# Later placement of the modulation reductions on the tensor engine, folded into the shared weight-tile routine

A Trainium2 kernel in raw Bass, reviewed for correctness before it was run.

## The reference

~~~python
import math
import jax
import jax.numpy as jnp
from jax import lax
import numpy as np
D_MODEL = 1024
BATCH = 1
SEQ = 256
DEPTH = 4
GRID_W = 64
CTX_LEN = 256
N_MIXERS = 3
Q_BLOCK = 128
ROPE_THETA = 10000.0
EPS = 1e-6
NEG_INF = -1e30
CONV_WIDTH = 3
N_MOD = 6
A_HEADS = 8
A_KV_HEADS = 2
A_HEAD_DIM = D_MODEL // A_HEADS
FILTER_BANDS = 16
FILTER_EMB_DIM = 1 + 2 * FILTER_BANDS
FILTER_WIDTH = 64
FILTER_SIN_FREQ = 1.0
DECAY_TARGET = 1e-2
DECAY_FAST_PCT = 0.3
DECAY_SLOW_PCT = 1.5
C_HEADS = 16
C_KV_HEADS = 2
C_HEAD_DIM = D_MODEL // C_HEADS
WINDOW = 128
D_FF = 2816
N_A = (DEPTH + 2) // 3
N_B = (DEPTH + 1) // 3
N_C = DEPTH // 3
kernel_name = "hybrid_interleaved_dit_ctx_prefix"
def _rmsnorm(x, g):
    xf = x.astype(jnp.float32)
    y = xf * lax.rsqrt(jnp.mean(xf * xf, axis=-1, keepdims=True) + EPS)
    return (y * g.astype(jnp.float32)).astype(x.dtype)
def _modulate(x, shift, scale):
    return x * (1.0 + scale) + shift
def _dwconv(u, w, b):
    half = CONV_WIDTH // 2
    l = u.shape[1]
    up = jnp.pad(u, ((0, 0), (half, half), (0, 0)))
    out = b
    for j in range(CONV_WIDTH):
        out = out + up[:, j:j + l] * w[j]
    return out
def _axial_rope(seq_len, head_dim):
    rows = seq_len // GRID_W
    row = jnp.repeat(jnp.arange(rows), GRID_W).astype(jnp.float32)
    col = jnp.tile(jnp.arange(GRID_W), rows).astype(jnp.float32)
    axis_dim = head_dim // 2
    inv = jnp.power(ROPE_THETA, -jnp.arange(0, axis_dim, 2, dtype=jnp.float32) / axis_dim)
    ang = jnp.concatenate([row[:, None] * inv[None], col[:, None] * inv[None]], axis=-1)
    return jnp.cos(ang), jnp.sin(ang)
def _rope(x, cos, sin):
    half = x.shape[-1] // 2
    shape = (cos.shape[0],) + (1,) * (x.ndim - 3) + (half,)
    cos = cos.reshape(shape).astype(x.dtype)
    sin = sin.reshape(shape).astype(x.dtype)
    x1, x2 = x[..., :half], x[..., half:]
    return jnp.concatenate([x1 * cos - x2 * sin, x1 * sin + x2 * cos], axis=-1)
def _project(h, w, bias, n_heads, n_kv, head_dim, with_q):
    q_cols = n_heads * head_dim
    if not with_q:
        w = w[:, q_cols:]
        bias = None if bias is None else bias[q_cols:]
    out = h @ w
    if bias is not None:
        out = out + bias
    bsz, l, _ = h.shape
    q = None
    if with_q:
        q = out[..., :q_cols].reshape(bsz, l, n_kv, n_heads // n_kv, head_dim)
        out = out[..., q_cols:]
    k, v = jnp.split(out, 2, axis=-1)
    return q, k.reshape(bsz, l, n_kv, head_dim), v.reshape(bsz, l, n_kv, head_dim)
def _dense_block_attention(q, k, v, scale):
    b, l, nkv, g, dh = q.shape
    nb = l // Q_BLOCK
    qb = jnp.moveaxis(q.reshape(b, nb, Q_BLOCK, nkv, g, dh), 1, 0)
    def one_block(qi):
        s = jnp.einsum('bqkgd,bskd->bkgqs', qi, k).astype(jnp.float32) * scale
        p = jax.nn.softmax(s, axis=-1).astype(v.dtype)
        return jnp.einsum('bkgqs,bskd->bqkgd', p, v)
    ob = lax.map(one_block, qb)
    return jnp.moveaxis(ob, 0, 1).reshape(b, l, nkv, g, dh)
def _sink_attention(q, k, v, sink_logit, scale):
    s = jnp.einsum('bqkgd,bskd->bkgqs', q, k).astype(jnp.float32) * scale
    s0 = jnp.broadcast_to(sink_logit[None, :, :, None, None], s.shape[:-1] + (1,))
    p = jax.nn.softmax(jnp.concatenate([s0, s], axis=-1), axis=-1)[..., 1:].astype(v.dtype)
    return jnp.einsum('bkgqs,bskd->bqkgd', p, v)
def _window_attention(q, k, v, kc, vc, sink_logit, scale):
    b, l, nkv, g, dh = q.shape
    nb = l // Q_BLOCK
    n_ctx = kc.shape[1]
    def band(t):
        tp = jnp.pad(t, ((0, 0), (Q_BLOCK, Q_BLOCK), (0, 0), (0, 0))).reshape(b, nb + 2, Q_BLOCK, nkv, dh)
        return jnp.concatenate([tp[:, :-2], tp[:, 1:-1], tp[:, 2:]], axis=2)
    kb, vb = band(k), band(v)
    qb = q.reshape(b, nb, Q_BLOCK, nkv, g, dh)
    offs = jnp.arange(3 * Q_BLOCK)[None, :] - Q_BLOCK
    rel = offs - jnp.arange(Q_BLOCK)[:, None]
    key_pos = jnp.arange(nb)[:, None] * Q_BLOCK + offs
    valid = (jnp.abs(rel) <= WINDOW)[None] & ((key_pos >= 0) & (key_pos < l))[:, None, :]
    def one_block(args):
        qi, ki, vi, mi = args
        s_loc = jnp.einsum('bqkgd,bskd->bkgqs', qi, ki).astype(jnp.float32) * scale
        s_loc = jnp.where(mi, s_loc, NEG_INF)
        s_ctx = jnp.einsum('bqkgd,bskd->bkgqs', qi, kc).astype(jnp.float32) * scale
        s0 = jnp.broadcast_to(sink_logit[None, :, :, None, None], s_ctx.shape[:-1] + (1,))
        p = jax.nn.softmax(jnp.concatenate([s0, s_ctx, s_loc], axis=-1), axis=-1).astype(v.dtype)
        return (jnp.einsum('bkgqs,bskd->bqkgd', p[..., 1:1 + n_ctx], vc)
                + jnp.einsum('bkgqs,bskd->bqkgd', p[..., 1 + n_ctx:], vi))
    ob = lax.map(one_block, (jnp.moveaxis(qb, 1, 0), jnp.moveaxis(kb, 1, 0), jnp.moveaxis(vb, 1, 0), valid))
    return jnp.moveaxis(ob, 0, 1).reshape(b, l, nkv, g, dh)
def _mixer_a(h_lat, h_ctx, w_qkv, q_gain, k_gain, w_out, cos, sin, need_ctx):
    scale = A_HEAD_DIM ** -0.5
    b, l, _ = h_lat.shape
    q, k, v = _project(h_lat, w_qkv, None, A_HEADS, A_KV_HEADS, A_HEAD_DIM, True)
    q = _rope(_rmsnorm(q, q_gain), cos, sin)
    k = _rope(_rmsnorm(k, k_gain), cos, sin)
    qc, kc, vc = _project(h_ctx, w_qkv, None, A_HEADS, A_KV_HEADS, A_HEAD_DIM, need_ctx)
    kc = _rmsnorm(kc, k_gain)
    k_all = jnp.concatenate([kc, k], axis=1)
    v_all = jnp.concatenate([vc, v], axis=1)
    o_lat = _dense_block_attention(q, k_all, v_all, scale).reshape(b, l, A_HEADS * A_HEAD_DIM) @ w_out
    o_ctx = None
    if need_ctx:
        oc = _dense_block_attention(_rmsnorm(qc, q_gain), kc, vc, scale)
        o_ctx = oc.reshape(b, h_ctx.shape[1], A_HEADS * A_HEAD_DIM) @ w_out
    return o_lat, o_ctx
def _hyena_filter(seq_len, w1, b1, w2, b2, w3, b3, w4):
    t = jnp.linspace(0.0, 1.0, seq_len, dtype=jnp.float32)[:, None]
    omega = (2.0 * math.pi / seq_len) * jnp.arange(seq_len, dtype=jnp.float32)
    bands = jnp.linspace(1e-4, FILTER_BANDS - 1, FILTER_BANDS, dtype=jnp.float32)
    ang = omega[:, None] * bands[None, :]
    z = jnp.concatenate([t, jnp.cos(ang), -jnp.sin(ang)], axis=-1)
    f = jnp.sin(FILTER_SIN_FREQ * (z @ w1 + b1))
    f = jnp.sin(FILTER_SIN_FREQ * (f @ w2 + b2))
    f = jnp.sin(FILTER_SIN_FREQ * (f @ w3 + b3))
    f = (f @ w4).astype(jnp.float32)
    rates = jnp.abs(jnp.linspace(math.log(DECAY_TARGET) / DECAY_FAST_PCT,
                                 math.log(DECAY_TARGET) / DECAY_SLOW_PCT, D_MODEL, dtype=jnp.float32))
    decay = jnp.exp(-t * rates[None, :])
    return f[:, :D_MODEL] * decay, f[:, D_MODEL:] * decay
def _bidir_long_conv(u, h_fwd, h_bwd, skip):
    l = u.shape[1]
    n = 2 * l
    filt = jnp.concatenate([h_fwd, jnp.zeros_like(h_fwd[:1]), h_bwd[:0:-1]], axis=0)
    uf = jnp.fft.rfft(u.astype(jnp.float32), n=n, axis=1)
    ff = jnp.fft.rfft(filt, n=n, axis=0)
    y = jnp.fft.irfft(uf * ff[None], n=n, axis=1)[:, :l]
    return (y + u.astype(jnp.float32) * skip.astype(jnp.float32)).astype(u.dtype)
def _hyena_mixer(h, w_in, b_in, conv_w, conv_b, f_w1, f_b1, f_w2, f_b2, f_w3, f_b3, f_w4, skip, w_out, b_out):
    u = _dwconv(h @ w_in + b_in, conv_w, conv_b)
    x0, x1, v = jnp.split(u, 3, axis=-1)
    h_fwd, h_bwd = _hyena_filter(h.shape[1], f_w1, f_b1, f_w2, f_b2, f_w3, f_b3, f_w4)
    v = _bidir_long_conv(v * x1, h_fwd, h_bwd, skip)
    return (v * x0) @ w_out + b_out
def _mixer_c(h_lat, h_ctx, w_qkv, b_qkv, sink, w_out, b_out, cos, sin, need_ctx):
    scale = C_HEAD_DIM ** -0.5
    b, l, _ = h_lat.shape
    q, k, v = _project(h_lat, w_qkv, b_qkv, C_HEADS, C_KV_HEADS, C_HEAD_DIM, True)
    q, k = _rope(q, cos, sin), _rope(k, cos, sin)
    qc, kc, vc = _project(h_ctx, w_qkv, b_qkv, C_HEADS, C_KV_HEADS, C_HEAD_DIM, need_ctx)
    sink_logit = sink.reshape(C_KV_HEADS, C_HEADS // C_KV_HEADS).astype(jnp.float32)
    o = _window_attention(q, k, v, kc, vc, sink_logit, scale)
    o_lat = o.reshape(b, l, C_HEADS * C_HEAD_DIM) @ w_out + b_out
    o_ctx = None
    if need_ctx:
        oc = _sink_attention(qc, kc, vc, sink_logit, scale)
        o_ctx = oc.reshape(b, h_ctx.shape[1], C_HEADS * C_HEAD_DIM) @ w_out + b_out
    return o_lat, o_ctx
def _conv_ffn(h, w_up, conv_w, conv_b, w_down):
    gate, up = jnp.split(h @ w_up, 2, axis=-1)
    return (jax.nn.silu(_dwconv(gate, conv_w, conv_b)) * up) @ w_down
def setup_inputs(seed: int = 0) -> dict:
    key = jax.random.key(seed)
    ks = iter(jax.random.split(key, 40))
    def nrm(shape, scale=1.0):
        return jax.random.normal(next(ks), shape, jnp.float32) * scale
    d = D_MODEL
    a_cols = (A_HEADS + 2 * A_KV_HEADS) * A_HEAD_DIM
    c_cols = (C_HEADS + 2 * C_KV_HEADS) * C_HEAD_DIM
    return {
        'x': nrm((BATCH, SEQ, d)),
        'c': nrm((BATCH, d)),
        'ctx': nrm((BATCH, CTX_LEN, d)),
        'c_ctx': nrm((d,)),
        'mod_w': nrm((DEPTH, d, N_MOD * d), d ** -0.5),
        'mod_b': nrm((DEPTH, N_MOD * d), 0.02),
        'norm_g': 1.0 + nrm((DEPTH, 4, d), 0.05),
        'ffn_w_up': nrm((DEPTH, d, 2 * D_FF), d ** -0.5),
        'ffn_conv_w': nrm((DEPTH, CONV_WIDTH, D_FF), CONV_WIDTH ** -0.5),
        'ffn_conv_b': nrm((DEPTH, D_FF), 0.02),
        'ffn_w_down': nrm((DEPTH, D_FF, d), D_FF ** -0.5),
        'a_w_qkv': nrm((N_A, d, a_cols), d ** -0.5),
        'a_q_gain': 1.0 + nrm((N_A, A_HEAD_DIM), 0.05),
        'a_k_gain': 1.0 + nrm((N_A, A_HEAD_DIM), 0.05),
        'a_w_out': nrm((N_A, A_HEADS * A_HEAD_DIM, d), (A_HEADS * A_HEAD_DIM) ** -0.5),
        'b_w_in': nrm((N_B, d, 3 * d), d ** -0.5),
        'b_b_in': nrm((N_B, 3 * d), 0.02),
        'b_conv_w': nrm((N_B, CONV_WIDTH, 3 * d), CONV_WIDTH ** -0.5),
        'b_conv_b': nrm((N_B, 3 * d), 0.02),
        'b_f_w1': nrm((N_B, FILTER_EMB_DIM, FILTER_WIDTH), FILTER_EMB_DIM ** -0.5),
        'b_f_b1': nrm((N_B, FILTER_WIDTH), 0.1),
        'b_f_w2': nrm((N_B, FILTER_WIDTH, FILTER_WIDTH), FILTER_WIDTH ** -0.5),
        'b_f_b2': nrm((N_B, FILTER_WIDTH), 0.1),
        'b_f_w3': nrm((N_B, FILTER_WIDTH, FILTER_WIDTH), FILTER_WIDTH ** -0.5),
        'b_f_b3': nrm((N_B, FILTER_WIDTH), 0.1),
        'b_f_w4': nrm((N_B, FILTER_WIDTH, 2 * d), FILTER_WIDTH ** -0.5),
        'b_skip': nrm((N_B, d)),
        'b_w_out': nrm((N_B, d, d), d ** -0.5),
        'b_b_out': nrm((N_B, d), 0.02),
        'c_w_qkv': nrm((N_C, d, c_cols), d ** -0.5),
        'c_b_qkv': nrm((N_C, c_cols), 0.02),
        'c_sink': nrm((N_C, C_HEADS)),
        'c_w_out': nrm((N_C, C_HEADS * C_HEAD_DIM, d), (C_HEADS * C_HEAD_DIM) ** -0.5),
        'c_b_out': nrm((N_C, d), 0.02),
    }
def reference(x, c, ctx, c_ctx, mod_w, mod_b, norm_g, ffn_w_up, ffn_conv_w, ffn_conv_b, ffn_w_down,
              a_w_qkv, a_q_gain, a_k_gain, a_w_out,
              b_w_in, b_b_in, b_conv_w, b_conv_b, b_f_w1, b_f_b1, b_f_w2, b_f_b2, b_f_w3, b_f_b3, b_f_w4,
              b_skip, b_w_out, b_b_out,
              c_w_qkv, c_b_qkv, c_sink, c_w_out, c_b_out):
    seq_len = x.shape[1]
    cos_a, sin_a = _axial_rope(seq_len, A_HEAD_DIM)
    cos_c, sin_c = _axial_rope(seq_len, C_HEAD_DIM)
    s_lat = jax.nn.silu(c)
    s_ctx = jax.nn.silu(c_ctx)
    h_lat, h_ctx = x, ctx
    for i in range(DEPTH):
        need_ctx = i < DEPTH - 1
        kind, j = i % N_MIXERS, i // N_MIXERS
        g = norm_g[i]
        m_lat = jnp.split((s_lat @ mod_w[i] + mod_b[i])[:, None, :], N_MOD, axis=-1)
        m_ctx = jnp.split(s_ctx @ mod_w[i] + mod_b[i], N_MOD, axis=-1)
        u_lat = _modulate(_rmsnorm(h_lat, g[0]), m_lat[0], m_lat[1])
        if kind == 0:
            u_ctx = _modulate(_rmsnorm(h_ctx, g[0]), m_ctx[0], m_ctx[1])
            o_lat, o_ctx = _mixer_a(u_lat, u_ctx, a_w_qkv[j], a_q_gain[j], a_k_gain[j], a_w_out[j],
                                    cos_a, sin_a, need_ctx)
        elif kind == 1:
            hy = (b_w_in[j], b_b_in[j], b_conv_w[j], b_conv_b[j], b_f_w1[j], b_f_b1[j], b_f_w2[j], b_f_b2[j],
                  b_f_w3[j], b_f_b3[j], b_f_w4[j], b_skip[j], b_w_out[j], b_b_out[j])
            o_lat = _hyena_mixer(u_lat, *hy)
            o_ctx = None
            if need_ctx:
                u_ctx = _modulate(_rmsnorm(h_ctx, g[0]), m_ctx[0], m_ctx[1])
                o_ctx = _hyena_mixer(u_ctx, *hy)
        else:
            u_ctx = _modulate(_rmsnorm(h_ctx, g[0]), m_ctx[0], m_ctx[1])
            o_lat, o_ctx = _mixer_c(u_lat, u_ctx, c_w_qkv[j], c_b_qkv[j], c_sink[j], c_w_out[j], c_b_out[j],
                                    cos_c, sin_c, need_ctx)
        ffn = (ffn_w_up[i], ffn_conv_w[i], ffn_conv_b[i], ffn_w_down[i])
        h_lat = h_lat + m_lat[2] * _rmsnorm(o_lat, g[1])
        f_lat = _conv_ffn(_modulate(_rmsnorm(h_lat, g[2]), m_lat[3], m_lat[4]), *ffn)
        h_lat = h_lat + m_lat[5] * _rmsnorm(f_lat, g[3])
        if need_ctx:
            h_ctx = h_ctx + m_ctx[2] * _rmsnorm(o_ctx, g[1])
            f_ctx = _conv_ffn(_modulate(_rmsnorm(h_ctx, g[2]), m_ctx[3], m_ctx[4]), *ffn)
            h_ctx = h_ctx + m_ctx[5] * _rmsnorm(f_ctx, g[3])
    return h_lat
_drawn_inputs = setup_inputs
def setup_inputs(seed=0):
    import zlib
    import numpy as np
    out = dict(_drawn_inputs(seed))
    spreads = {}
    factors = {'ffn_conv_b': 4.547,
     'a_q_gain': 4.871,
     'a_k_gain': 4.345,
     'b_b_in': 3.776,
     'b_conv_b': 4.085,
     'b_b_out': 23.629,
     'c_b_qkv': 4.864,
     'c_sink': 8.0,
     'c_b_out': 4.963}
    for name, (base, spread) in spreads.items():
        noise = np.random.default_rng([zlib.crc32(name.encode()), seed]).standard_normal(out[name].shape)
        drawn = base * np.exp(spread * noise) if base else spread * noise
        out[name] = jnp.asarray(drawn.astype(out[name].dtype))
    for name, factor in factors.items():
        out[name] = (out[name] * factor).astype(out[name].dtype)
    return out
~~~

## The kernel before

This version passed the check below.

Parts that the change does not touch are left out, as marked.

~~~python
import math
from contextlib import ExitStack
import numpy as np
import concourse.bass as bass
from concourse import mybir
F32 = mybir.dt.float32
F32R = mybir.dt.float32r
ALU = mybir.AluOpType
ACT = mybir.ActivationFunctionType
AX = mybir.AxisListType
P = 128
D = 1024
KT = D // P
SEQ = 256
CTX = 256
TOK = SEQ + CTX
DEPTH = 4
GRID_W = 64
DFF = 2816
FM = DFF // P
EPS = 1e-6
TW = 256
A_HEADS, A_KV, A_DH = 8, 2, 128
C_HEADS, C_KV, C_DH = 16, 2, 64
FEMB, FW = 33, 64
NMOD = 6
MB = NMOD * D // TW
NFREQ = 2 * SEQ
KIND = [i % 3 for i in range(DEPTH)]
ROWS = [("norm_g", DEPTH * 4 * KT), ("ffn_conv_w", DEPTH * 3 * FM), ("ffn_conv_b", DEPTH * FM),
# ... lines 31 to 38 left out
NPAR = -(-_n // P)
TILES = []
FIRST = {}
for _i in range(DEPTH):
# ... lines 43 to 55 left out
    FIRST["up", _i] = len(TILES)
    for _t in range(FM // 2):
        TILES += [("ffn_w_up", _i, 0, KT, TW * _t, TW), ("ffn_w_up", _i, 0, KT, DFF + TW * _t, TW)]
    FIRST["down", _i] = len(TILES)
    for _t in range(4):
        TILES += [("ffn_w_down", _i, r, min(8, FM - r), TW * _t, TW) for r in range(0, FM, 8)]
NT = len(TILES)
def constants():
# ... lines 64 to 121 left out
def build(nc, a, out):
    es = ExitStack()
    with es:
        def sem(name):
            return es.enter_context(nc.semaphore(name))
        slab_words = 54400
        es.enter_context(nc.sbuf_tensor("slab", [P, slab_words + 8], F32))
# ... lines 129 to 137 left out
        H = place("h", [P, KT, TOK])
        U_AT = cur[0]
        UH = place("u_hi", [P, KT, TOK], F32R)
        UL = place("u_lo", [P, KT, TOK], F32R)
        M0 = cur[0]
        MH = place("mid_hi", [P, FM, TOK], F32R)
        ML = place("mid_lo", [P, FM, TOK], F32R)
        M_END = cur[0]
        RAW = place("w_raw", [P, 2, KT * TW])
        WH = place("w_hi", [P, 2, KT * TW], F32R)
        WL = place("w_lo", [P, 2, KT * TW], F32R)
        SQ_AT = cur[0]
        SQ = place("squares", [P, 2, TOK])
        CV = place("conv", [P, 2, TOK])
        MR = place("mod_raw", [P, 2, 4, TW])
        MA_AT = cur[0]
        MA = place("mod_acc", [P, 2, 2, TW])
# ... lines 155 to 165 left out
        OF = place("o_mlp", [P, KT, TOK], at=U_AT)
# ... lines 167 to 186 left out
        YS, VX, IF = region(("y_spec", [P, 2, 4, 512], 4 * (16 * TOK + 5 * D + 12 * P)),
                            ("x1v_tok", [P, 2, 2, 512], None), ("idft", [P, 4, SEQ], None))
        FA = place("f_act", [P, 2, SEQ], at=SQ_AT)
        FT = place("f_arg", [P, 2, SEQ], at=SQ_AT + 8 * SEQ)
        VC = place("v_conv", [P, 2, TOK], at=MA_AT)
# ... lines 192 to 195 left out
        lo4 = es.enter_context(nc.psum_tensor("lo4", [P, 4, 512], F32))
        stat = es.enter_context(nc.psum_tensor("stat", [P, 512], F32))
        modp = es.enter_context(nc.psum_tensor("modp", [P, 512], F32))
        hi2 = es.enter_context(nc.psum_tensor("hi2", [P, 2, 512], F32))
# ... lines 200 to 212 left out
        on_dve, on_pool, h_ready = sem("on_dve"), sem("on_pool"), sem("h_ready")
        hn_dve, hn_pool, uf_ready, uh_ready, u_ready = (sem("hn_dve"), sem("hn_pool"), sem("uf_ready"),
                                                        sem("uh_ready"), sem("u_ready"))
        o_ready = sem("o_ready")
        tap0, tap1, conv_done, silu_done = sem("tap0"), sem("tap1"), sem("conv_done"), sem("silu_done")
        mf_ready, mh_ready, ml_ready = sem("mf_ready"), sem("mh_ready"), sem("ml_ready")
        out_turned, out_copied, out_stored = sem("out_turned"), sem("out_copied"), sem("out_stored")
        q_evac, q_sq, q_turned, q_root, q_cos, q_roped = (sem("q_evac"), sem("q_sq"), sem("q_turned"), sem("q_root"),
# ... lines 221 to 233 left out
        NL = [TOK if i < DEPTH - 1 else SEQ for i in range(DEPTH)]
        def col(name, r, n=1):
            return par[:, ROW0[name] + r:ROW0[name] + r + n]
        ATT = [i for i in range(DEPTH) if KIND[i] != 1]
        EV = {i: 12 if KIND[i] == 0 else 10 for i in ATT}
        HEADS = {i: A_HEADS if KIND[i] == 0 else C_HEADS for i in ATT}
        VCH = {i: 2 if KIND[i] == 0 else 1 for i in ATT}
# ... lines 241 to 244 left out
        def norms_ahead(i):
            return 10 * len([j for j in ATT if j < i and KIND[j] == 0])
        PAIRS = []
        for i in range(DEPTH):
            PAIRS += [("in", i, t) for t in range(12 if KIND[i] == 1 else 6)]
            PAIRS += [("out", i, t) for t in range(4)]
            PAIRS += [("up", i, t) for t in range(FM)]
            PAIRS += [("down", i, t) for t in range(4)]
        PAIR0 = {(ph, i): q for q, (ph, i, t) in enumerate(PAIRS) if t == 0}
        def released(q):
            ph, i, t = PAIRS[q]
            if ph == "in" and KIND[i] == 0:
                return q_evac, ahead(EV, i) + 2 * t + 2
            if ph == "in" and KIND[i] == 2:
                return q_evac, ahead(EV, i) + (2 * t + 2 if t < 4 else t + 5)
            if ph == "in":
# ... lines 261 to 263 left out
            if ph == "down":
                return o_ready, (2 * i + 1) * KT + 2 * t + 2
            return (conv_done, i * FM + t + 2) if t % 2 == 0 else (mf_ready, i * FM + t + 1)
        def mods_at(n):
            for i in range(DEPTH - 1):
                k = 2 * MB * (i + 1)
# ... lines 270 to 274 left out
                    return [k + 24 + 2 * (n - FIRST["down", i]), k + 25 + 2 * (n - FIRST["down", i])]
            return []
        block = es.enter_context(nc.Block())
        @block.sync
        def _(sp):
            sp.wait_ge(rows_clear, 1)
            for name, k in ROWS:
                src = a[name]
                flat = src.rearrange({1: "(r q) -> r q", 2: "a (r q) -> (a r) q",
                                      3: "a b (r q) -> (a b r) q"}[len(src.shape)], q=P)
                r = 0
                while r < k:
                    g = ROW0[name] + r
                    m = min(k - r, P - g % P)
                    sp.dma_start(PR[g % P:g % P + m, g // P, :], flat[r:r + m, :]).then_inc(rows_in, 16)
                    r += m
            sp.dma_start(ident_t[:, :], a["k_ident"]).then_inc(const_in, 16)
            def raw(n):
                if n >= NT:
                    return
                name, j, r0, nr, c0, w = TILES[n]
                if n >= 2:
                    sp.wait_ge(lo_ready, n - 1)
                src = a[name][j, r0 * P:(r0 + nr) * P, c0:c0 + w].rearrange("(k p) n -> p k n", p=P)
                sp.dma_start(RAW[:, n % 2, 0:nr * w].rearrange("p (k n) -> p k n", n=w),
                             src).then_inc(raw_in[n % 2], 16)
            def mod(k):
                layer, r = divmod(k, 2 * MB)
                if k >= 2:
                    sp.wait_ge(mod_step, 8 * (k - 1))
                src = a["mod_w"][layer, (r % 2) * 4 * P:(r % 2) * 4 * P + 4 * P, (r // 2) * TW:(r // 2) * TW + TW]
                sp.dma_start(MR[:, k % 2, :, :], src.rearrange("(k p) n -> p k n", p=P)).then_inc(mod_in[k % 2], 16)
            mod(0)
            mod(1)
            for t in range(4):
                src = a["x"] if t < 2 else a["ctx"]
                sp.dma_start(XR[:, t, :], src[0, (t % 2) * P:(t % 2) * P + P, :]).then_inc(x_in, 16)
            sp.dma_start(RC[:, 0:2 * TOK + P], a["k_rope_a"]).then_inc(start_in, 16)
            sp.dma_start(sinkb[:, :], a["c_sink"].broadcast_to([P, C_HEADS])).then_inc(start_in, 16)
            raw(0)
            raw(1)
            for k in range(2, 2 * MB + 2):
                mod(k)
            raw(2)
            raw(3)
            k = 2 * MB + 2
            for n in range(NT):
                raw(n + 4)
                for _m in mods_at(n):
                    if k < 2 * MB * DEPTH:
                        mod(k)
                        k += 1
            for t in range(2):
                sp.wait_ge(out_copied, 2 * t + 2)
                sp.dma_start(out[0, t * P:t * P + P, :], XR[:, t, :]).then_inc(out_stored, 16)
            sp.wait_ge(out_stored, 32)
        @block.tensor
        def _(pe):
            mm = nc.tensor.matmul
            def reduce_mod(k):
                layer, r = divmod(k, 2 * MB)
                if r == 0 and layer > 0:
                    pe.wait_ge(mod_final, layer)
                pe.wait_ge(mod_step, 8 * (k + 1))
                for v in range(2):
                    for cc in range(2):
                        at = v * NMOD * KT + (r // 2) * 2 + cc
                        last = mm(modp[:, at:at + 1], MA[:, k % 2, v, cc * P:(cc + 1) * P], ones[:, 0:1],
                                  start=(r % 2 == 0 and v == 0 and cc == 0), stop=(r % 2 == 1), skip_group_check=True)
                last.then_inc(mod_reduced, 1)
            def tile(n, q, N, hi, lo, first, last, kt0=0, arrive=None, mid=None):
                nr, w = TILES[n][3], TILES[n][5]
                b0 = 2 * (q % 2)
                if first and q >= 2:
                    pe.wait_ge(*released(q - 2))
                pe.wait_ge(lo_ready, n + 1)
                h3 = WH[:, n % 2, 0:nr * w].rearrange("p (k n) -> p k n", n=w)
                l3 = WL[:, n % 2, 0:nr * w].rearrange("p (k n) -> p k n", n=w)
                for k in range(nr):
                    if arrive:
                        arrive(kt0 + k)
                    for m in range(w // P):
                        o = bank[b0 + m][:, 0:N]
                        c = slice(m * P, (m + 1) * P)
                        x, y = hi[:, kt0 + k, 0:N], lo[:, kt0 + k, 0:N]
                        mm(o, h3[:, k, c], x, start=(first and k == 0), stop=False)
                        mm(o, h3[:, k, c], y, start=False, stop=False)
                        ins = mm(o, l3[:, k, c], x, start=False, stop=(last and k == nr - 1))
                    if mid and k == nr // 2 - 1:
                        mid()
                ins.then_inc(tile_done, 1)
            def stat_chunk(seq, c, N):
                s = seq * KT + c
                if c == 0 and seq > 0:
                    pe.wait_ge(root_ready, seq)
                pe.wait_ge(sq_ready, s + 1)
                mm(bank[4][:, 0:N], ones[:, :], SQ[:, s % 2, 0:N], start=(c == 0), stop=(c == KT - 1)).then_inc(stat_step, 1)
            pe.wait_ge(const_in, 16)
            pe.wait_ge(rows_in, 16 * N_ROW_DMAS)
            for t in range(NPAR):
                last = nc.tensor.transpose(bank[6 + t // 4][:, (t % 4) * P:(t % 4 + 1) * P], PR[:, t, :], ident)
            last.then_inc(par_turned, 1)
            pe.wait_ge(x_in, 64)
            for c in range(KT):
                if c >= 4:
                    pe.wait_ge(h_loaded, c - 3)
                for t in range(4):
                    last = nc.tensor.transpose(bank[c % 4][:, t * P:(t + 1) * P], XR[:, t, c * P:(c + 1) * P], ident)
                last.then_inc(x_turned, 1)
            pe.wait_ge(consts_set, 1)
            for k in range(2 * MB):
                reduce_mod(k)
            def turn_q(i, r):
                g = turns_ahead(i) + r
                N = NL[i] if r < 8 else TOK
                if r >= 2:
                    pe.wait_ge(q_roped, g - 1)
                if r == 0:
                    pe.wait_ge(mod_final, i + 1)
                    pe.wait_ge(*((tab_in, TAB_AT[i]) if i else (start_in, 32)))
                if KIND[i] == 0:
                    pe.wait_ge(q_evac, ahead(EV, i) + r + 1)
                    mm(bank[4 + r % 2][:, 0:N], ones[:, :], SQ[:, r % 2, 0:N], start=True, stop=True)
                    mm(bank[6 + r % 2][:, 0:N], rope_mat(0), QK[:, r, 0:N], start=True, stop=True).then_inc(q_turned, 1)
                elif r < 8:
                    pe.wait_ge(q_evac, ahead(EV, i) + r + 1)
                    mm(bank[6 + r % 2][:, 0:N], rope_mat(0), QK[:, r, 0:N], start=True, stop=True).then_inc(q_turned, 1)
                else:
                    pe.wait_ge(q_evac, ahead(EV, i) + 9)
                    mm(bank[4 + r % 2], rope_mat(1 + 2 * (r - 8)), QK[:, 8, :], start=True, stop=True)
                    mm(bank[6 + r % 2], rope_mat(2 + 2 * (r - 8)), QK[:, 8, :], start=True, stop=True).then_inc(q_turned, 1)
            def turn_v(i, j):
                pe.wait_ge(q_evac, ahead(EV, i) + EV[i] - VCH[i] + j + 1)
                pe.wait_ge(q_roped, turns_ahead(i) + 9 + j)
                src = QK[:, EV[i] - VCH[i] + j, :]
                for t in range(4):
                    last = nc.tensor.transpose(bank[4 + j][:, t * P:(t + 1) * P], src[:, t * P:(t + 1) * P], ident)
                last.then_inc(v_turned, 1)
            def attention(i):
                G, A = ahead(HEADS, i), KIND[i] == 0
                ctx = NL[i] == TOK
                part = A_HEADS // A_KV if A else C_HEADS // C_KV
                def scores(h):
                    g = G + h
                    if h == 0:
                        pe.wait_ge(q_roped, turns_ahead(i) + 10)
                        pe.wait_ge(v_ready, ahead(VCH, i) + VCH[i])
                    else:
                        pe.wait_ge(s_exp, g)
                    if A:
                        q, k = QK[:, h, :], QK[:, 8 + h // part, :]
                    else:
                        ps = slice(64 * (h % 2), 64 * (h % 2) + 64)
                        q, k = QK[ps, h // 2, :], KD[ps, h // part, :]
                    for b in range(2):
                        last = mm(bank[6 + b], q[:, b * P:(b + 1) * P], k[:, 0:TOK], start=True, stop=True)
                    if ctx:
                        for b in range(2):
                            last = mm(bank[4][:, b * CTX:(b + 1) * CTX], q[:, SEQ + b * P:SEQ + (b + 1) * P],
                                      k[:, SEQ:TOK], start=True, stop=True)
                    last.then_inc(s_ready, 1)
                def turn(h):
# ... lines 437 to 513 left out
                        pe.wait_ge(z_conv, 3 * KT)
                        pe.wait_ge(root_ready, 3)
                    else:
                        pe.wait_ge(c_vt_act, w)
                        pe.wait_ge(c_vt_dve, w)
                    for tt in range(2):
                        for c in range(4):
                            last = nc.tensor.transpose(bank[4 + tt][:, c * P:(c + 1) * P],
                                                       XV[:, 4 * hf + c, st * SEQ + tt * P:st * SEQ + (tt + 1) * P], ident)
                    last.then_inc(c_turned, 1)
                def forward(w):
                    pe.wait_ge(c_vt_act, w + 1)
                    pe.wait_ge(c_vt_dve, w + 1)
                    if w == 0:
                        pe.wait_ge(*released(PAIR0["out", 1] - 1))
                    else:
                        pe.wait_ge(c_prod, 8 * w)
                    for j in range(4):
                        for tt in range(2):
                            last = mm(bank[j], DF[:, tt, j * P:(j + 1) * P], VX[:, w % 2, tt, :],
                                      start=(tt == 0), stop=(tt == 1))
                    last.then_inc(c_fwd, 1)
                def inverse(w):
                    pe.wait_ge(c_y, 4 * (w + 1))
                    if w == 0:
                        pe.wait_ge(tab_in, TAB_AT[1] + 16)
                        pe.wait_ge(f_sev, 10)
                    else:
                        pe.wait_ge(c_skip, 4 * w)
                    for c in range(4):
                        for j in range(4):
                            last = mm(bank[6 + c // 2][:, (c % 2) * SEQ:(c % 2 + 1) * SEQ], YS[:, w % 2, j, c * P:(c + 1) * P],
                                      IF[:, j, :], start=(j == 0), stop=(j == 3))
                    last.then_inc(c_inv, 1)
                turn(0)
                forward(0)
                turn(1)
                for w in range(4):
                    if w < 3:
                        forward(w + 1)
                    inverse(w)
                    if w < 2:
                        turn(w + 2)
            for i in range(DEPTH):
                N = NL[i]
                for c in range(KT):
                    stat_chunk(4 * i, c, TOK)
                n0, q0 = FIRST["in", i], PAIR0["in", i]
                if KIND[i] == 1:
                    for t in range(12):
                        tile(n0 + t, q0 + t, TOK, UH, UL, True, True,
                             arrive=(lambda k, b=2 * i * KT: pe.wait_ge(u_ready, b + k + 1)) if t == 0 else None)
                        filter_stage(t)
                    long_conv()
                    arrive = lambda k: pe.wait_ge(c_lo, 8 * (k // 4 + 1))
                else:
                    for t in range(6):
                        nt = TOK if t >= 4 else N
                        tile(n0 + t, q0 + t, nt, UH, UL, True, True,
                             arrive=(lambda k, b=2 * i * KT: pe.wait_ge(u_ready, b + k + 1)) if t == 0 else None)
                        if t > 0:
                            turn_q(i, 2 * t - 2)
                            turn_q(i, 2 * t - 1)
                    for j in range(VCH[i]):
                        turn_v(i, j)
                    attention(i)
                    G, per = ahead(HEADS, i), HEADS[i] // KT
                    arrive = lambda k, G=G, per=per: pe.wait_ge(ao_lo, G + per * (k + 1))
                n0, q0 = FIRST["out", i], PAIR0["out", i]
                for t in range(4):
                    before = [k for k in mods_at(n0 + t - 1)] if t else []
                    for k in before:
                        reduce_mod(k)
                    tile(n0 + t, q0 + t, N, UH, UL, True, True, arrive=arrive if t == 0 else None)
                    if t > 0:
                        stat_chunk(4 * i + 1, 2 * t - 2, N)
                        stat_chunk(4 * i + 1, 2 * t - 1, N)
                stat_chunk(4 * i + 1, 6, N)
                stat_chunk(4 * i + 1, 7, N)
                for c in range(KT):
                    stat_chunk(4 * i + 2, c, N)
                n0, q0 = FIRST["up", i], PAIR0["up", i]
                for t in range(FM):
                    ks = mods_at(n0 + t - 1) if t else []
                    tile(n0 + t, q0 + t, N, UH, UL, True, True,
                         arrive=(lambda k, b=(2 * i + 1) * KT: pe.wait_ge(u_ready, b + k + 1)) if t == 0 else None,
                         mid=(lambda ks=ks: [reduce_mod(k) for k in ks]))
                n0, q0 = FIRST["down", i], PAIR0["down", i]
                for t in range(12):
                    pair, third = divmod(t, 3)
                    n = n0 + t
                    ks = mods_at(n - 1)[-1:]
                    tile(n, q0 + pair, N, MH, ML, third == 0, third == 2, kt0=8 * third,
                         arrive=(lambda k, b=i * FM: pe.wait_ge(ml_ready, b + k + 1)) if pair == 0 else None,
                         mid=(lambda ks=ks: [reduce_mod(k) for k in ks]))
                    for k in mods_at(n)[:-1]:
                        reduce_mod(k)
                    if third == 0 and pair > 0:
                        stat_chunk(4 * i + 3, 2 * pair - 2, N)
                        stat_chunk(4 * i + 3, 2 * pair - 1, N)
                for k in mods_at(n0 + 11)[-1:]:
                    reduce_mod(k)
                stat_chunk(4 * i + 3, 6, N)
                stat_chunk(4 * i + 3, 7, N)
            for x in range(4):
                t, g = divmod(x, 2)
                for c in range(4):
                    if t == 0:
                        pe.wait_ge(h_ready, (2 * DEPTH - 1) * KT + 4 * g + c + 1)
                    last = nc.tensor.transpose(bank[x][:, c * P:(c + 1) * P], H[:, 4 * g + c, t * P:(t + 1) * P], ident)
                last.then_inc(out_turned, 1)
        @block.scalar
        def _(act):
            f = nc.scalar.activation
            def hi(n):
                if n >= NT:
                    return
                words = TILES[n][3] * TILES[n][5]
                act.wait_ge(raw_in[n % 2], 16 * (n // 2 + 1))
                if n >= 2:
                    act.wait_ge(tile_done, n - 1)
                f(WH[:, n % 2, 0:words], RAW[:, n % 2, 0:words], ACT.Copy).then_inc(hi_ready, 1)
            def square(seq, c, src, N, **kw):
                s = seq * KT + c
                if s >= 2:
                    act.wait_ge(stat_step, s - 1)
                f(SQ[:, s % 2, 0:N], src, ACT.Square, **kw).then_inc(sq_ready, 1)
            def root(seq, dst, N):
                act.wait_ge(stat_step, KT * (seq + 1))
                f(dst[:, 0:N], bank[4][:, 0:N], ACT.Sqrt, scale=1.0 / D, bias=eps[:, :]).then_inc(root_ready, 1)
            def pre_norm(i, w, N):
                seq, k = 4 * i + 2 * w, 2 * i + w
                for c in range(KT):
                    if k == 0:
                        act.wait_ge(h_loaded, c + 1)
                    else:
                        act.wait_ge(h_ready, (k - 1) * KT + c + 1)
                    square(seq, c, H[:, c, 0:N], N)
                root(seq, R2, N)
                for c in range(KT):
                    act.wait_ge(uf_ready, k * KT + c + 1)
                    f(UH[:, c, 0:N], TC[:, c, 0:N], ACT.Copy).then_inc(uh_ready, 1)
            def o_chunks(seq, t, q, dst, N, bias):
                for m in range(2):
                    c = 2 * t + m
                    src = bank[2 * (q % 2) + m][:, 0:N]
                    if bias:
                        square(seq, c, src, N, bias=col(bias, c))
                        f(dst[:, c, 0:N], src, ACT.Identity, bias=col(bias, c)).then_inc(o_ready, 1)
                    else:
                        square(seq, c, src, N)
                        f(dst[:, c, 0:N], src, ACT.Copy).then_inc(o_ready, 1)
            act.wait_ge(par_ready, 2)
            act.wait_ge(consts_set, 1)
            f(S2[:, 0, :], col("c", 0, KT), ACT.Silu)
            f(S2[:, 1, :], col("c_ctx", 0, KT), ACT.Silu).then_inc(silu_ready, 1)
            for c in range(KT):
                act.wait_ge(x_turned, c + 1)
                f(H[:, c, :], bank[c % 4], ACT.Copy).then_inc(h_loaded, 1)
            hi(0)
            hi(1)
            def attention_in(i):
                n0, q0, A = FIRST["in", i], PAIR0["in", i], KIND[i] == 0
                E = ahead(EV, i)
                def q_roots(t):
                    for r in (2 * t, 2 * t + 1):
                        g, gn = turns_ahead(i) + r, norms_ahead(i) + r
                        N = NL[i] if r < 8 else TOK
                        act.wait_ge(q_turned, g + 1)
                        if r >= 2:
                            act.wait_ge(q_roped, g - 1)
                        f(CV[:, r % 2, 0:N], bank[4 + r % 2][:, 0:N], ACT.Sqrt, scale=1.0 / A_DH,
                          bias=eps[:, :]).then_inc(q_root, 1)
                for t in range(6):
                    act.wait_ge(tile_done, n0 + t + 1)
                    hi(n0 + t + 2)
                    b0 = 2 * ((q0 + t) % 2)
                    if A:
                        for m in range(2):
                            c = 2 * t + m
                            N = NL[i] if c < 8 else TOK
# ... lines 695 to 701 left out
                            else:
                                f(QK[:, c, :], src, ACT.Copy).then_inc(q_evac, 1)
                        if t > 0 and t < 6:
                            q_roots(t - 1)
                    else:
# ... lines 707 to 709 left out
            def attention(i):
                G, A = ahead(HEADS, i), KIND[i] == 0
# ... lines 712 to 752 left out
            def hyena_in():
                n0, q0 = FIRST["in", 1], PAIR0["in", 1]
                for t in range(12):
                    act.wait_ge(tile_done, n0 + t + 1)
                    hi(n0 + t + 2)
                    for m in range(2):
                        c = 2 * t + m
# ... lines 760 to 800 left out
            for i in range(DEPTH):
                N = NL[i]
# ... lines 803 to 810 left out
                for t in range(4):
                    act.wait_ge(tile_done, n0 + t + 1)
                    hi(n0 + t + 2)
                    o_chunks(4 * i + 1, t, q0 + t, OM, N, (None, "b_b_out", "c_b_out")[KIND[i]])
                root(4 * i + 1, R1, N)
                pre_norm(i, 1, N)
                n0, q0 = FIRST["up", i], PAIR0["up", i]
                for s in range(FM // 2):
                    g = n0 + 2 * s
                    act.wait_ge(tile_done, g + 1)
                    hi(g + 2)
                    for m in range(2):
                        c = 2 * s + m
                        if c >= 2:
                            act.wait_ge(ml_ready, i * FM + c - 1)
                        f(CV[:, m, 0:N], bank[2 * ((q0 + 2 * s) % 2) + m][:, 0:N], ACT.Identity,
                          scale=col("ffn_conv_w", (3 * i + 1) * FM + c), bias=col("ffn_conv_b", i * FM + c)).then_inc(tap0, 1)
                    for m in range(2):
                        c = 2 * s + m
                        act.wait_ge(conv_done, i * FM + c + 1)
                        f(CV[:, m, 0:N], CV[:, m, 0:N], ACT.Silu).then_inc(silu_done, 1)
                    act.wait_ge(tile_done, g + 2)
                    hi(g + 3)
                    for m in range(2):
                        c = 2 * s + m
                        act.wait_ge(mf_ready, i * FM + c + 1)
                        f(MH[:, c, 0:N], CV[:, m, 0:N], ACT.Copy).then_inc(mh_ready, 1)
                n0, q0 = FIRST["down", i], PAIR0["down", i]
                for t in range(12):
                    pair, third = divmod(t, 3)
                    act.wait_ge(tile_done, n0 + t + 1)
                    hi(n0 + t + 2)
                    if third == 2:
                        o_chunks(4 * i + 3, pair, q0 + pair, OF, N, None)
                root(4 * i + 3, R1, N)
            for x in (1, 3):
# ... lines 847 to 850 left out
        def _(dve):
            tt, ts, stt = nc.vector.tensor_tensor, nc.vector.tensor_scalar, nc.vector.scalar_tensor_tensor
            chained = [0]
            def link(ins):
                chained[0] += 1
                ins.then_inc(dve_chain, 1)
                dve.wait_ge(dve_chain, chained[0])
            def lo(n):
                if n >= NT:
                    return
# ... lines 861 to 877 left out
            def finish_mod(i):
                dve.wait_ge(mod_reduced, 2 * MB * (i + 1))
                W = NMOD * KT
# ... lines 881 to 913 left out
            def pre_norm(i, w, N):
# ... lines 915 to 918 left out
                def low(c):
                    dve.wait_ge(uh_ready, k * KT + c + 1)
                    tt(UL[:, c, 0:N], TC[:, c, 0:N], UH[:, c, 0:N].bitcast(F32), ALU.subtract).then_inc(u_ready, 1)
                normed(0)
                for c in range(KT):
# ... lines 924 to 944 left out
            for k in range(2 * MB):
                mod(k)
            lo(0)
            lo(1)
            finish_mod(0)
            def rope(i, t):
                for r in (2 * t, 2 * t + 1):
                    g = turns_ahead(i) + r
                    N = NL[i] if r < 8 else TOK
# ... lines 954 to 970 left out
            def attention_in(i):
                n0 = FIRST["in", i]
                for t in range(6):
                    lo(n0 + t + 2)
                    if t == 0:
                        dve.wait_ge(*((tab_in, TAB_AT[i]) if i else (start_in, 32)))
# ... lines 977 to 989 left out
            def attention(i):
                G, A = ahead(HEADS, i), KIND[i] == 0
# ... lines 992 to 1042 left out
            def hyena_in():
                n0 = FIRST["in", 1]
                TWO_PI = 2.0 * math.pi
                C1 = 6.28125
                MAGIC = 1.5 * 2.0 ** 23
                for t in range(12):
                    lo(n0 + t + 2)
                    for m in range(2):
                        c = 2 * t + m
# ... lines 1052 to 1060 left out
                        ins = stt(d3[:, :, 0:SEQ - 1], z3[:, :, 1:SEQ], col("b_conv_w", 6 * KT + cm), d3[:, :, 0:SEQ - 1],
                                  ALU.mult, ALU.add)
                        if t >= 4 and isv:
                            link(ins)
                            xv = XV[:, 2 * s + m, :]
# ... lines 1066 to 1133 left out
            for i in range(DEPTH):
                N = NL[i]
# ... lines 1136 to 1143 left out
                for t in range(4):
                    lo(n0 + t + 2)
                    for k in mods_at(n0 + t):
                        mod(k)
                residual(i, 0, OM, N)
                pre_norm(i, 1, N)
                n0, q0 = FIRST["up", i], PAIR0["up", i]
                V = N // SEQ
                def halves(x):
                    return x[:, 0:N].rearrange("p (v t) -> p v t", v=V)
                for s in range(FM // 2):
                    lo(n0 + 2 * s + 2)
                    gate = [halves(bank[2 * ((q0 + 2 * s) % 2) + m]) for m in range(2)]
                    conv = [halves(CV[:, m, :]) for m in range(2)]
                    for m in range(2):
                        c = 2 * s + m
                        dve.wait_ge(tap0, i * FM + c + 1)
                        stt(conv[m][:, :, 1:SEQ], gate[m][:, :, 0:SEQ - 1], col("ffn_conv_w", 3 * i * FM + c),
                            conv[m][:, :, 1:SEQ], ALU.mult, ALU.add).then_inc(tap1, 1)
                    for m in range(2):
                        c = 2 * s + m
                        dve.wait_ge(tap1, i * FM + c + 1)
                        stt(conv[m][:, :, 0:SEQ - 1], gate[m][:, :, 1:SEQ], col("ffn_conv_w", (3 * i + 2) * FM + c),
                            conv[m][:, :, 0:SEQ - 1], ALU.mult, ALU.add).then_inc(conv_done, 1)
                    for k in mods_at(n0 + 2 * s):
                        mod(k)
                    lo(n0 + 2 * s + 3)
                    for m in range(2):
                        c = 2 * s + m
                        dve.wait_ge(tile_done, n0 + 2 * s + 2)
                        dve.wait_ge(silu_done, i * FM + c + 1)
                        tt(CV[:, m, 0:N], CV[:, m, 0:N], bank[2 * ((q0 + 2 * s + 1) % 2) + m][:, 0:N],
                           ALU.mult).then_inc(mf_ready, 1)
                    for k in mods_at(n0 + 2 * s + 1):
                        mod(k)
                n0 = FIRST["down", i]
                for t in range(12):
                    lo(n0 + t + 2)
                    for k in mods_at(n0 + t):
                        mod(k)
                residual(i, 1, OF, N)
# ... lines 1185 to 1192 left out
        def _(pool):
# ... lines 1194 to 1205 left out
            def attention_in(i):
                pool.wait_ge(*((tab_in, TAB_AT[i]) if i else (start_in, 32)))
                for r in range(10 if KIND[i] == 0 else 8):
                    N = NL[i] if r < 8 else TOK
                    pool.wait_ge(q_turned, turns_ahead(i) + r + 1)
                    tt(QK[:, r, 0:N], QK[:, r, 0:N], cosT[:, 0:N], ALU.mult).then_inc(q_cos, 1)
            def attention(i):
                G = ahead(HEADS, i)
# ... lines 1214 to 1254 left out
            def load_filter():
                pool.wait_ge(u_ready, 2 * KT + KT)
                for dst, src in ((FA[0:FEMB, 0, :], a["k_zt"]), (FWT[0:FEMB, 0:FW], a["b_f_w1"][0]),
                                 (FWT[0:FW, FW:2 * FW], a["b_f_w2"][0]), (FWT[0:FW, 2 * FW:3 * FW], a["b_f_w3"][0]),
# ... lines 1259 to 1267 left out
            for i in range(DEPTH):
                N = NL[i]
# ... lines 1270 to 1279 left out
                pre_norm(i, 1, N)
                for c in range(FM):
                    pool.wait_ge(mh_ready, i * FM + c + 1)
                    tt(ML[:, c, 0:N], CV[:, c % 2, 0:N], MH[:, c, 0:N].bitcast(F32), ALU.subtract).then_inc(ml_ready, 1)
                residual(i, 1, OF, N)
SLAB_AT = 8320
ROPE_COLS = 2 * TOK + 5 * P + 2 * TOK
N_ROW_DMAS = sum((ROW0[name] + k - 1) // P - ROW0[name] // P + 1 for name, k in ROWS)
TAB_AT = {1: 16 * 13, 2: 16 * 15, 3: 16 * 16}
# ... lines 1289 to 1292 left out
_INS = ["x", "c", "ctx", "c_ctx", "mod_w", "mod_b", "norm_g", "ffn_w_up", "ffn_conv_w", "ffn_conv_b", "ffn_w_down",
# ... lines 1294 to 1296 left out
def kernel(**inputs):
# ... lines 1298 to 1303 left out
    aps = {name: nc.dram_tensor("in_" + name, v.shape, mybir.dt.from_np(v.dtype), kind="ExternalInput").ap()
           for name, v in arrays.items()}
    out = nc.dram_tensor("out_0", (1, SEQ, D), F32, kind="ExternalOutput").ap()
# ... lines 1307 to 1310 left out
~~~

## The change

The next layer's modulation vectors are computed in chunks beside the current layer's projections: the vector engine accumulates a chunk in `MA` and the tensor engine reduces it over partitions into `modp`. The change gives the vector engine about one more weight tile of time before the tensor engine needs a chunk, so the tensor engine stalls less. The last chunk of a tile is now reduced in the middle of the tile two places later, inside `tile` itself. Any earlier chunk is reduced by `end_mods` after the following tile, and the chunks still open after the down projection are reduced in a short tail.

~~~diff
--- before.py
+++ after.py
@@ -341,9 +341,9 @@
                         at = v * NMOD * KT + (r // 2) * 2 + cc
                         last = mm(modp[:, at:at + 1], MA[:, k % 2, v, cc * P:(cc + 1) * P], ones[:, 0:1],
                                   start=(r % 2 == 0 and v == 0 and cc == 0), stop=(r % 2 == 1), skip_group_check=True)
                 last.then_inc(mod_reduced, 1)
-            def tile(n, q, N, hi, lo, first, last, kt0=0, arrive=None, mid=None):
+            def tile(n, q, N, hi, lo, first, last, kt0=0, arrive=None):
                 nr, w = TILES[n][3], TILES[n][5]
                 b0 = 2 * (q % 2)
                 if first and q >= 2:
                     pe.wait_ge(*released(q - 2))
@@ -359,11 +359,15 @@
                         x, y = hi[:, kt0 + k, 0:N], lo[:, kt0 + k, 0:N]
                         mm(o, h3[:, k, c], x, start=(first and k == 0), stop=False)
                         mm(o, h3[:, k, c], y, start=False, stop=False)
                         ins = mm(o, l3[:, k, c], x, start=False, stop=(last and k == nr - 1))
-                    if mid and k == nr // 2 - 1:
-                        mid()
+                    if k == nr // 2 - 1:
+                        for x in mods_at(n - 2)[-1:] if n >= 2 else []:
+                            reduce_mod(x)
                 ins.then_inc(tile_done, 1)
+            def end_mods(n):
+                for x in mods_at(n - 1)[:-1]:
+                    reduce_mod(x)
             def stat_chunk(seq, c, N):
                 s = seq * KT + c
                 if c == 0 and seq > 0:
                     pe.wait_ge(root_ready, seq)
@@ -580,12 +584,10 @@
                     G, per = ahead(HEADS, i), HEADS[i] // KT
                     arrive = lambda k, G=G, per=per: pe.wait_ge(ao_lo, G + per * (k + 1))
                 n0, q0 = FIRST["out", i], PAIR0["out", i]
                 for t in range(4):
-                    before = [k for k in mods_at(n0 + t - 1)] if t else []
-                    for k in before:
-                        reduce_mod(k)
                     tile(n0 + t, q0 + t, N, UH, UL, True, True, arrive=arrive if t == 0 else None)
+                    end_mods(n0 + t)
                     if t > 0:
                         stat_chunk(4 * i + 1, 2 * t - 2, N)
                         stat_chunk(4 * i + 1, 2 * t - 1, N)
                 stat_chunk(4 * i + 1, 6, N)
@@ -593,26 +595,22 @@
                 for c in range(KT):
                     stat_chunk(4 * i + 2, c, N)
                 n0, q0 = FIRST["up", i], PAIR0["up", i]
                 for t in range(FM):
-                    ks = mods_at(n0 + t - 1) if t else []
                     tile(n0 + t, q0 + t, N, UH, UL, True, True,
-                         arrive=(lambda k, b=(2 * i + 1) * KT: pe.wait_ge(u_ready, b + k + 1)) if t == 0 else None,
-                         mid=(lambda ks=ks: [reduce_mod(k) for k in ks]))
+                         arrive=(lambda k, b=(2 * i + 1) * KT: pe.wait_ge(u_ready, b + k + 1)) if t == 0 else None)
+                    end_mods(n0 + t)
                 n0, q0 = FIRST["down", i], PAIR0["down", i]
                 for t in range(12):
                     pair, third = divmod(t, 3)
                     n = n0 + t
-                    ks = mods_at(n - 1)[-1:]
                     tile(n, q0 + pair, N, MH, ML, third == 0, third == 2, kt0=8 * third,
-                         arrive=(lambda k, b=i * FM: pe.wait_ge(ml_ready, b + k + 1)) if pair == 0 else None,
-                         mid=(lambda ks=ks: [reduce_mod(k) for k in ks]))
-                    for k in mods_at(n)[:-1]:
-                        reduce_mod(k)
+                         arrive=(lambda k, b=i * FM: pe.wait_ge(ml_ready, b + k + 1)) if pair == 0 else None)
+                    end_mods(n)
                     if third == 0 and pair > 0:
                         stat_chunk(4 * i + 3, 2 * pair - 2, N)
                         stat_chunk(4 * i + 3, 2 * pair - 1, N)
-                for k in mods_at(n0 + 11)[-1:]:
+                for k in mods_at(n0 + 10)[-1:] + mods_at(n0 + 11):
                     reduce_mod(k)
                 stat_chunk(4 * i + 3, 6, N)
                 stat_chunk(4 * i + 3, 7, N)
             for x in range(4):
~~~

## The check

The check is the build for the chip, then a run in the instruction-level simulator with its race detector on. The run must end, and the outputs must be finite and agree with the reference within bounds. The ways it can end:

A. it passes
B. a data race: two accesses to the same memory (SBUF, PSUM or DRAM) that nothing orders, a PSUM bank conflict among them
C. a semaphore race: a wait that different increments can meet, or an increment or clear that is not ordered with a wait and can change what the wait sees
D. deadlock or hang: instructions wait on each other for ever, whether the build finds the cycle, the simulator stops, or the run times out
E. NaN or inf turns up in an output or on the way
F. wrong values: finite, but they differ from the reference by more than the check allows
G. a read of memory that was never written or still holds another tile's data, or an access out of bounds
H. the build refuses the kernel: no space, an operand or instruction that the hardware rules do not allow, or a check of the builder such as low-precision accumulation
I. the chip stops the program with an error

## The review, before the run

**Order inside one layer.** `mods_at` gives two chunks per down tile; call them a_t and b_t. The visible reductions leave one chunk per up tile and two among the first out tiles.
- A single chunk of tile n is reduced mid tile n+2.
- a_t is reduced after down tile t+1, and b_t mid tile t+2.
- The tail reduces b_10, a_11, b_11. The order is ascending, so the even/odd `start` pairing in `modp` holds.

**Deadlock, layer 0.** `reduce_mod` mid tile n needs DVE's chunk of n-2, which comes after `lo(n)` in DVE's program and, outside down, needs nothing later than the end of tile n-2. In down, b_t needs b_{t-1}, reduced mid tile t+1, and that tile's weights are already split. SP's `raw(n+4)` still runs ahead. No cycle found.

**Shadowing.** `for x in mods_at(...)` reuses `x`, which is reassigned for each `m`. Safe.

**PSUM.** `modp` appears to be bank 5 and the open tile group uses banks 0–3. Reductions in out start later than before, so attention's use of bank 5 is finished.

**Least trust: `tile` is also called by the "in" phase.** The old code passed `mid` only from up and down; the new lookup runs for every tile. Tiles are numbered in execution order, so FIRST["in", i+1] = FIRST["down", i] + 12.
- In tile 0 looks at `mods_at(down 10)[-1:]`, which is b_10.
- In tile 1 looks at `mods_at(down 11)[-1:]`, which is b_11.

The tail `mods_at(n0 + 10)[-1:] + mods_at(n0 + 11)` has already reduced both. They are reduced twice, and `mod_reduced` gains two extra increments at the start of layers 1, 2 and 3.

**Direct effect of the duplicates.** Their `mod_step` waits are already met. They write `modp` after `finish_mod` has read it, because the in tile waits for `u_ready`, which depends on the new modulation. The `modp` values they leave are not used, and later even chunks start afresh. `VC` shares `MA`'s address, but the visible `t >= 4 and isv` suggests it is written several tiles later.

**Effect of the count.** `MA` has two slots (`k % 2`), so DVE's `mod(k)` must wait until chunk k-2 is reduced. That body is left out; the wait must be `mod_reduced >= k-1`. From layer 1 on, the wait is met two reductions early.
- Up phase: still ordered. DVE has passed `lo(n+2)` or a `tile_done` wait for tile n, and the needed reduction is mid tile n.
- Layer 1 down, t=0, b_0 = 96+25 = 121: `MA` slot 1 holds chunk 119 (up tile 21), now read mid down tile 1. The wait for 120 is met once chunks 0..117 are reduced (118 + 2). DVE otherwise knows only that down tile 0 is done. Its write of 121 and PE's read of 119 are unordered.
- a_t for t ≥ 1: a_{t-1} is read after tile t's `tile_done`, which is all that DVE has waited for. Also unordered.
- Layer 2 has four surplus counts, so the same hole is wider.

`finish_mod` is probably still safe. If it follows `residual`, that waits for the root, whose last `stat_chunk`s PE issues after the tail.

**Would timing hide it?** DVE does `lo` and a whole chunk before b_t, so PE may usually read first and the values may survive. A detector that credits a wait only with the increments needed to reach its count still reports the pair on `MA`. Surplus counts cannot hang a `wait_ge`. All `mod_reduced` increments come from PE in order, so a semaphore race is unlikely.

Shapes, dtypes, bounds and SBUF space do not change.

Chances: A 10%, B 74%, C 4%, D 3%, E 1%, F 6%, G 1%, H 1%, I 0%.

Forecast: B

## The result

The version failed with a data race.

~~~text
RaceCondition: Single-core race (core 0)
WRITE(mod_acc_60) without proper synchronization with prior op READ(mod_acc_60) which is PE instruction #4903, but this WRITE is only synchronized with PE instructions through #4878.
Prior Instruction I-6351 :  PE Matmult wait:S[mod_step]>=960 out=[dt.float32@modp_set+22:[[512, 128], [1, 1]]] in=[dt.float32@ones_63_set:[[128, 128], [1, 1]], dt.float32@mod_acc_60_set+512:[[1024, 128], [1, 128]]] start_tensor_calc=False stop_tensor_calc=True tile_size=(128, 128) tile_position=(0, 0) 
Current Instruction I-18095 : DVE TensorScalarPtr wait:S[mod_reduced]>=120 out=[dt.float32@mod_acc_60_set+512:[[1024, 128], [1, 256]]] in=[dt.float32@mod_raw_59_set+1024:[[2048, 128], [1, 256]], dt.float32@silu_c_64_set+4:[[16, 128], [1, 1]]] op0=AluOpType.mult reverse0=False op1=AluOpType.bypass reverse1=False apply_transpose=False is_tensor_scalar_addr=False is_scalar_tensor_tensor=False is_tensor_tensor_scan=False negate_second_output=False  update:S[mod_step]++1
~~~

## The repair

A later version passed the same check. Against the failing version:

~~~diff
--- before.py
+++ after.py
@@ -336,38 +336,38 @@
                 if r == 0 and layer > 0:
                     pe.wait_ge(mod_final, layer)
                 pe.wait_ge(mod_step, 8 * (k + 1))
                 for v in range(2):
                     for cc in range(2):
                         at = v * NMOD * KT + (r // 2) * 2 + cc
                         last = mm(modp[:, at:at + 1], MA[:, k % 2, v, cc * P:(cc + 1) * P], ones[:, 0:1],
                                   start=(r % 2 == 0 and v == 0 and cc == 0), stop=(r % 2 == 1), skip_group_check=True)
                 last.then_inc(mod_reduced, 1)
-            def tile(n, q, N, hi, lo, first, last, kt0=0, arrive=None):
+            def tile(n, q, N, hi, lo, first, last, kt0=0, arrive=None, fresh=False):
                 nr, w = TILES[n][3], TILES[n][5]
                 b0 = 2 * (q % 2)
                 if first and q >= 2:
                     pe.wait_ge(*released(q - 2))
                 pe.wait_ge(lo_ready, n + 1)
                 h3 = WH[:, n % 2, 0:nr * w].rearrange("p (k n) -> p k n", n=w)
                 l3 = WL[:, n % 2, 0:nr * w].rearrange("p (k n) -> p k n", n=w)
                 for k in range(nr):
                     if arrive:
                         arrive(kt0 + k)
                     for m in range(w // P):
                         o = bank[b0 + m][:, 0:N]
                         c = slice(m * P, (m + 1) * P)
                         x, y = hi[:, kt0 + k, 0:N], lo[:, kt0 + k, 0:N]
                         mm(o, h3[:, k, c], x, start=(first and k == 0), stop=False)
                         mm(o, h3[:, k, c], y, start=False, stop=False)
                         ins = mm(o, l3[:, k, c], x, start=False, stop=(last and k == nr - 1))
                     if k == nr // 2 - 1:
-                        for x in mods_at(n - 2)[-1:] if n >= 2 else []:
+                        for x in mods_at(n - 2)[-1:] if not fresh else []:
                             reduce_mod(x)
                 ins.then_inc(tile_done, 1)
             def end_mods(n):
                 for x in mods_at(n - 1)[:-1]:
                     reduce_mod(x)
             def stat_chunk(seq, c, N):
                 s = seq * KT + c
                 if c == 0 and seq > 0:
                     pe.wait_ge(root_ready, seq)
@@ -560,27 +560,29 @@
                         turn(w + 2)
             for i in range(DEPTH):
                 N = NL[i]
                 for c in range(KT):
                     stat_chunk(4 * i, c, TOK)
                 n0, q0 = FIRST["in", i], PAIR0["in", i]
                 if KIND[i] == 1:
                     for t in range(12):
                         tile(n0 + t, q0 + t, TOK, UH, UL, True, True,
-                             arrive=(lambda k, b=2 * i * KT: pe.wait_ge(u_ready, b + k + 1)) if t == 0 else None)
+                             arrive=(lambda k, b=2 * i * KT: pe.wait_ge(u_ready, b + k + 1)) if t == 0 else None,
+                             fresh=True)
                         filter_stage(t)
                     long_conv()
                     arrive = lambda k: pe.wait_ge(c_lo, 8 * (k // 4 + 1))
                 else:
                     for t in range(6):
                         nt = TOK if t >= 4 else N
                         tile(n0 + t, q0 + t, nt, UH, UL, True, True,
-                             arrive=(lambda k, b=2 * i * KT: pe.wait_ge(u_ready, b + k + 1)) if t == 0 else None)
+                             arrive=(lambda k, b=2 * i * KT: pe.wait_ge(u_ready, b + k + 1)) if t == 0 else None,
+                             fresh=True)
                         if t > 0:
                             turn_q(i, 2 * t - 2)
                             turn_q(i, 2 * t - 1)
                     for j in range(VCH[i]):
                         turn_v(i, j)
                     attention(i)
                     G, per = ahead(HEADS, i), HEADS[i] // KT
                     arrive = lambda k, G=G, per=per: pe.wait_ge(ao_lo, G + per * (k + 1))
                 n0, q0 = FIRST["out", i], PAIR0["out", i]
~~~

## Which parts matter

Each of these was run through the same check:

- only the part of the repair at lines 345 to 345 (from `def tile(n, q, N, hi, lo, first, last, kt0=0, arrive=None):`) of the failing version: failed with a data race, as before
- the repair without its part at lines 364 to 364 (from `for x in mods_at(n - 2)[-1:] if n >= 2 else []:`) of the failing version: failed with a data race, as before
- the repair without its part at lines 569 to 569 (from `arrive=(lambda k, b=2 * i * KT: pe.wait_ge(u_ready, b + k + 1)) if t =`) of the failing version: failed with a data race, as before
- the repair without its part at lines 577 to 577 (from `arrive=(lambda k, b=2 * i * KT: pe.wait_ge(u_ready, b + k + 1)) if t =`) of the failing version: failed with a data race, as before

## Why

**The fault.** The reduction lookup moved into `tile`, which every phase calls, and its guard excludes only the first two tiles of the program:

`for x in mods_at(n - 2)[-1:] if n >= 2 else []:`

At the first two "in" tiles of layer 1, `n - 2` is down tile 10, then down tile 11, of layer 0. By the visible `return`, with k = 48, their last chunks are 48+25+20 = 93 and 48+25+22 = 95. The tail `mods_at(n0 + 10)[-1:] + mods_at(n0 + 11)` has already reduced 93, 94 and 95. So chunks 93 and 95 are reduced a second time, and each repeat adds one to `mod_reduced`.

**The arithmetic of the message.**
- The read waits for `mod_step` >= 960 = 8 × 120, so it belongs to chunk 119. That is slot 1 of `MA` (`mod_acc_60_set+512`). In its layer r = 119 − 96 = 23, so the column is 2 × 11 = 22, as in `modp_set+22`.
- The write is also to slot 1 and waits for `mod_reduced` >= 120. It is chunk 121, second of the pair 120, 121 that `mods_at` gives for down tile 0 of layer 1. The slot's previous chunk is 119, and 120 reductions in order would have included it.
- With two repeats, the 120th increment comes from the 118th chunk, number 117. The wait no longer covers 118 or 119.

Chunk 119 is the last before the down phase. It appears to belong to the last up tile, so PE reduces it in the middle of down tile 1. That point is 4 × 2 × 3 = 24 matmuls into the tile. If the checker numbers only matmuls, with waits folded into them, #4903 is the first matmul after those 24 and #4878 is the last matmul of down tile 0. DVE runs `lo(n0 + t + 2)` before that write. The body of `lo` is left out, but a wait there for down tile 0 would explain "only synchronized with PE instructions through #4878".

**The repair.** `fresh=True` on both "in" call sites, together with `if not fresh`, stops the repeats. `mod_reduced` then counts each chunk once, PE raises it in order, and a wait for 120 again means chunk 119 has been read. This is a cure: no wait was added, and the existing one regained its meaning. The later placement, `end_mods` and the tail are all kept in the passing version.

The partial runs agree:
- The new parameter alone still races, since nothing uses it.
- Keeping the old condition still races.
- Leaving out the argument at the layer 1 call (line 569) still races. The message's write is in layer 1.
- Leaving it out at the other call (line 577) still races. Of the layers that use this call, only layer 2 both repeats reductions and still has chunks to compute afterwards. Layer 0 has no earlier chunks to repeat, if `mods_at` gives none for the negative tile numbers that this partial run passes it, and layer 3 computes no further modulation.

Dropping `n >= 2` is safe because tiles 0 and 1 are "in" tiles of layer 0, which now pass `fresh=True`.

**What stays open.** The messages of the partial runs are not shown, so the exact pair in layer 2 is inferred. Whether the simulated values were wrong is not shown either. Whether the repeats would race under the older, earlier placement of the reductions was not run.

## On a chip

It could do harm on a chip: with the wait met early, nothing orders DVE's write of chunk 121 after PE's read of chunk 119, and if DVE got there first, layer 2's modulation would be wrong without an error. This rests on the code and on the Trainium skill's big-picture page, which says the engines run in parallel and meet only through semaphores; how likely the bad order is on silicon is not shown.

## The review in hindsight

The forecast was right, and the review named the very pair in the message. The deciding step was to ask who else calls the changed routine: "`tile` is also called by the "in" phase". It followed the tile numbering across the layer boundary, compared the lookup with the tail list, and found two reductions done twice.

It then carried the surplus into the consumer's wait instead of stopping at the harmless `modp` values. "The wait for 120 is met once chunks 0..117 are reduced (118 + 2)" is the arithmetic of the message. The body of DVE's `mod` was left out, and the wait `mod_reduced >= k-1` was derived from the two `MA` slots; the printed wait of 120 for chunk 121 confirms it. It also separated the race from timing, noting that the values might survive while the pair stayed unordered.

Its further claim that the a_t chunks are also unordered is consistent with the code but not shown by the run.

## What to carry to other kernels

When work moves from chosen callers into a shared routine, list every caller and evaluate the new lookup at the first trips of each phase, especially where an index minus two reaches back into the previous phase. Compare the result with any tail that already drains the same items. A repeated unit of work may leave harmless data and still add to a semaphore, and each surplus count lets a later "at least" wait on buffer reuse pass one item early.
